# A change to a kernel

A Trainium2 kernel in Tile for eight cores. Each change is traced through the code before it is run; then its result is given, and at the end why.

## The inputs

From the reference program:

~~~python
D_MODEL = 1024
BATCH = 1
SEQ = 1024
DEPTH = 2
CTX_LEN = 256
GRID_W = 64
ROPE_THETA = 10000.0
NORM_EPS = 1e-6
RET_HEADS = 4
RET_DK = 32
RET_DV = 64
RET_CHUNK = 128
RET_WIDTH = RET_HEADS * RET_DV
MLA_HEADS = 8
MLA_Q_RANK = 384
MLA_KV_RANK = 256
MLA_NOPE = 64
MLA_ROPE = 32
MLA_DV = 64
MLA_SCALE = (MLA_NOPE + MLA_ROPE) ** -0.5
ATTN_BLOCK = 128
MLA_WIDTH = MLA_HEADS * MLA_DV
POOL_WINDOWS = (2, 4, 8, 16)
POOL_GROUP = 64
POOL_WIDTH = 4 * POOL_GROUP
MIX_WIDTH = RET_WIDTH + MLA_WIDTH + POOL_WIDTH
IN_SECTIONS = (RET_HEADS * RET_DK, RET_HEADS * RET_DK, RET_WIDTH, RET_WIDTH,
               MLA_Q_RANK, MLA_KV_RANK, MLA_ROPE, POOL_WIDTH)
IN_WIDTH = 2 * RET_HEADS * RET_DK + 2 * RET_WIDTH + MLA_Q_RANK + MLA_KV_RANK + MLA_ROPE + POOL_WIDTH
D_FF = 2816
CONV_WIDTH = 3
kernel_name = 'hybrid_ret_mla_pool_prefix_dit'
~~~

The reference program's inputs, by name, type and shape, before any split over the cores:

~~~text
x: bfloat16 [1, 1024, 1024]
c: bfloat16 [1, 1024]
ctx: bfloat16 [1, 256, 1024]
c_ctx: bfloat16 [1024]
w_mod: bfloat16 [2, 1024, 6144]
b_mod: bfloat16 [2, 6144]
norm1_g: bfloat16 [2, 1024]
w_in: bfloat16 [2, 1024, 1696]
ret_decay_f: bfloat16 [2, 4]
ret_decay_b: bfloat16 [2, 4]
mla_q_norm_g: bfloat16 [2, 384]
w_uq: bfloat16 [2, 384, 768]
mla_kv_norm_g: bfloat16 [2, 256]
w_ukv: bfloat16 [2, 256, 1024]
pool_w: bfloat16 [2, 4, 64, 64]
pool_scale: bfloat16 [2, 256]
w_out: bfloat16 [2, 1024, 1024]
norm2_g: bfloat16 [2, 1024]
w_up: bfloat16 [2, 1024, 5632]
conv_w: bfloat16 [2, 3, 5632]
conv_b: bfloat16 [2, 5632]
w_down: bfloat16 [2, 2816, 1024]
final_norm_g: bfloat16 [1024]
~~~

## The kernel

This version passes the check below. Parts that the changes do not touch are left out, as marked.

~~~python
import numpy as np
import ml_dtypes
import concourse.bass as bass
from concourse import mybir
from concourse.bass import ds
from concourse.libnrt import PhysicalAddress, get_dma_mask_from_physical, logical_to_physical_core_id
BF = mybir.dt.bfloat16
F32 = mybir.dt.float32
ALU = mybir.AluOpType
ACT = mybir.ActivationFunctionType
AX = mybir.AxisListType
GROUPS = [list(range(8))]
R8 = ("core_a", "core_b", "hbm")
P = 128
# ... lines 15 to 18 left out
NT = 160
# ... lines 20 to 43 left out
def _tables():
# ... lines 45 to 47 left out
    qc = np.zeros((P, 8, NT), np.float32)
# ... lines 49 to 55 left out
    for r in range(8):
        sl, sc = slice(128 * r, 128 * r + 128), slice(32 * r, 32 * r + 32)
# ... lines 58 to 60 left out
        hc = np.zeros((8, 16, 4, 32), np.float32)
        if r > 0:
            h[r - 1, 8:] = bl[:, 128 * r - 8:128 * r, sl].transpose(1, 0, 2)
            hc[r - 1, 8:] = bc[:, 32 * r - 8:32 * r, sc].transpose(1, 0, 2)
        if r < 7:
            h[r + 1, :8] = bl[:, 128 * r + 128:128 * r + 136, sl].transpose(1, 0, 2)
            hc[r + 1, :8] = bc[:, 32 * r + 32:32 * r + 40, sc].transpose(1, 0, 2)
        pb[r, :, 512:1024] = h.reshape(P, 512)
        pb[r, :, 1152:1280] = hc.reshape(P, 128)
# ... lines 70 to 106 left out
    cf[:, 546] = np.maximum(31 - t, 0)
    cf[:, 547] = np.minimum(t, 31)
    for h in range(4):
        cf[32 * h:32 * h + 32, 548 + h] = 1
    cf[:, 552:556] = cf[:, 548:552] * KS
    return _bf(cb), cf, _bf(pb), pf
def kernel(tc, ins, outs):
    nc = tc.nc
    out = outs[0]
    V, A, G, T, S = nc.vector, nc.scalar, nc.gpsimd, nc.tensor, nc.sync
    cbn, cfn, pbn, pfn = _tables()
    cb_d, cf_d = nc.inline_tensor(cbn, name="cb_tab"), nc.inline_tensor(cfn, name="cf_tab")
    pb_d, pf_d = nc.inline_tensor(pbn, name="pb_tab"), nc.inline_tensor(pfn, name="pf_tab")
    pid = nc.partition_id()
    sb = tc.sbuf_pool(name="sb", bufs=1)
    wp = tc.sbuf_pool(name="wp", bufs=NB)
    ps = tc.tile_pool(name="ps", bufs=8, space=bass.MemoryType.PSUM)
    with sb as sb, wp as wp, ps as ps:
        def after(inst, first, sync=False):
            first = getattr(first, "ins", first)
            kind = mybir.DependencyClass.Sync if sync else mybir.DependencyClass.NoSync
# ... lines 128 to 135 stand in the diff
        st0 = tl([32, 128], BF, "st0")
        S.dma_start(out=st0[0:8, :], in_=ins["c"][0].rearrange("(a f) -> a f", f=128))
        S.dma_start(out=st0[8:16, :], in_=ins["c_ctx"].rearrange("(a f) -> a f", f=128))
        cb = tl([P, 1584], BF, "cb")
        G.dma_start(out=cb[:, 0:128], in_=cb_d[:, 0:128])
        cf = tl([P, 556], F32, "cf")
        G.dma_start(out=cf[:], in_=cf_d[:])
        lgr = tl([P, 2, 2, 4], BF, "lgr")
        for f, nm in enumerate(("ret_decay_f", "ret_decay_b")):
            A.dma_start(out=lgr[:, :, f, :], in_=ins[nm][:, :].partition_broadcast(P))
        wm0 = tl([P, 8, 256], BF, "wm0")
        S.dma_start(out=wm0[:], in_=ins["w_mod"][0].rearrange("(k p) n -> p k n", p=P)[:, :, ds(pid * 256, 256)])
        xin = tl([P, 1024], BF, "xin")
        xcin = tl([32, 1024], BF, "xcin")
        A.dma_start(out=xin[:], in_=ins["x"][0])
        A.dma_start(out=xcin[:], in_=ins["ctx"][0])
        off = {}
        stg = [tl([P, 128], BF, f"stg{i}") for i in range(4)]
        cur = [0]
        def stage(key, ap, per, eng):
            n = ap.shape[0]
# ... lines 157 to 159 left out
            while done < n:
                i, r = divmod(cur[0], P)
                m = min(n - done, P - r)
                d_ = eng.dma_start(out=stg[i][r:r + m, :], in_=ap[done:done + m, :])
                if eng is S:
# ... lines 165 to 186 left out
        def wdma(dst, src):
            i = S.dma_start(out=dst, in_=src)
# ... lines 189 to 193 left out
        def wdma2(dst, src):
            wdma(dst[:, 0:4], src[:, 0:4])
            wdma(dst[:, 4:8], src[:, 4:8])
        def wtile():
            return wp.tile([P, 8, 512], BF, name="w", tag="w", bufs=NB)
# ... lines 199 to 244 left out
        def load_ffn(l):
            w = ins["w_up"][l].rearrange("(k p) (ab n) -> p k ab n", p=P, ab=2)
            ups = []
            for c in range(11):
                t = wp.tile([P, 8, 2, 256], BF, name="w", tag="w", bufs=NB)
# ... lines 250 to 254 left out
            for c in range(6):
                t = wp.tile([P, 4, 1024], BF, name="w", tag="w", bufs=NB)
# ... lines 257 to 262 left out
        ident = cb[:, 0:128]
# ... lines 264 to 274 left out
        pt = pa([P, 16], BF)
        T.transpose(pt[:], st0[0:16, :], ident[0:16, 0:16])
        cr = tl([P, 16], F32, "cr")
        V.tensor_copy(cr[:], pt[:])
# ... lines 279 to 285 left out
        modT = [tl([P, 48, 2], F32, f"modT{l}") for l in range(2)]
        def mod_mm(dst, wt, m0, n):
            pm = pa([P, n, 2])
# ... lines 289 to 292 left out
            V.tensor_copy(dst, pm[:])
# ... lines 294 to 296 left out
        def gather(dst, src, pat, stream=None):
            with tc.collective(replica_groups=GROUPS, shared_outs=[dst], sems=1) as c:
                inc = c.remote_dma_broadcast_einops(dst, src, remote_sem=c.sems[0], repeat=pat)
                gate.append(c.last_trigger)
                c.wait_inc(c.sems[0], inc, acquire=[dst])
        def a2a(dst, src, pat, **kw):
            with tc.collective(replica_groups=GROUPS, shared_outs=[dst], sems=1) as c:
                inc = c.remote_dma_broadcast_einops(dst, src, remote_sem=c.sems[0], rearrange=pat, **kw)
                c.wait_inc(c.sems[0], inc, acquire=[dst])
        gather(mr0[:], ms0[:], "R p m a -> S p R m a")
        xT = tl([P, 8, NT], F32, "xT")
        for k in range(8):
            pt = pa([P, NT], BF)
            T.transpose(pt[:, 0:128], xin[:, 128 * k:128 * k + 128], ident)
            T.transpose(pt[:, 128:160], xcin[:, 128 * k:128 * k + 128], ident[0:32, 0:32])
            (V.tensor_copy if k % 2 else A.copy)(xT[:, k, :], pt[:])
# ... lines 313 to 315 left out
        vT = tl([P, 4, 128], F32, "vT")
        def vec_tile(i):
            n = (126, 128, 128, 120)[i]
            pt = pa([P, 128], BF)
            T.transpose(pt[:, 0:n], stg[i][0:n, :], ident[0:n, 0:n])
            V.tensor_copy(vT[:, i, 0:n], pt[:, 0:n])
        vf = vT[:].rearrange("p a b -> p (a b)")
        def vec(key, n):
            return vf[:, off[key]:off[key] + n]
        vec_tile(0)
        V.tensor_tensor(modT[0][:, 0:16, :], mr0[:].rearrange("p r m a -> p (r m) a"),
# ... lines 327 to 346 left out
        def decay_kd(l, step=2):
            if step != 1:
                kd = tl([P, 4, 4], F32, f"kd{l}")
                for i in range(4):
                    (G if l else V).tensor_scalar(kd[:, i, :], lgh[:, l, i % 2, :], cf[:, 544 + i:545 + i], None, ALU.mult)
                decs[l] = [kd]
            if step:
                A.activation(decs[l][0][:], decs[l][0][:], ACT.Exp)
# ... lines 355 to 364 left out
        def dec_tab(l):
            D, TF, TB, TC, co, rows = decs[l][1:7]
            for dst, r, n in zip((TF, TB, TC), rows, (128, 128, 32)):
                (G if l else V).tensor_tensor(dst[:], r[:, 0:n].unsqueeze(1).to_broadcast([P, 4, n]),
# ... lines 369 to 373 left out
        def dec_e(l, h):
            if h == 0:
                es[l] = sb.tile([P, 2, 4, 128], F32, name="dtmp", tag="W", bufs=1)
            if l:
                if h < 2:
                    G.tensor_tensor(es[l][:, h], cf[:, 128 * h:128 * h + 128].unsqueeze(1).to_broadcast([P, 4, 128]),
                                    lgh[:, l, h, :].unsqueeze(2).to_broadcast([P, 4, 128]), ALU.mult)
                elif h == 2:
                    G.tensor_tensor(es[l][:, 0], es[l][:, 0], es[l][:, 1], ALU.add)
                return
            es0 = es[l][:, 0]
            V.tensor_scalar(es0[:, h, :], cf[:, 0:128], lgh[:, l, 0, h:h + 1], None, ALU.mult)
            V.scalar_tensor_tensor(es0[:, h, :], cf[:, 128:256], lgh[:, l, 1, h:h + 1], es0[:, h, :], ALU.mult, ALU.add)
# ... lines 387 to 390 left out
        hT = tl([P, 8, NT], BF, "hT")
        h2e = tl([P, 8, 164], BF, "h2e")
        K_aug = sb.tile([97, 1280], BF, name="K_aug", tag="xin", bufs=1)
        Q_aug = sb.tile([97, 1280], BF, name="Q_aug", tag="xcin", bufs=1)
# ... lines 395 to 399 left out
        ckv_all = tl([P, 2, 8, NT], BF, "ckv_all")
        kr_all = tl([32, 8, NT], BF, "kr_all")
        ea = tl([P, 2, 256], BF, "ea")
        def rstd_from(dst, psum):
            A.activation(dst, psum, ACT.Ln, bias=epsc[0:dst.shape[0], :])
            A.activation(dst, dst, ACT.Exp, scale=-0.5)
        def warm(n, rhs=None):
            if rhs is None:
                rhs = last_sq[0][:, 0:4, 0:128]
            pw = pa([P, 4, 128])
            for _ in range(n):
                T.matmul(pw[:], lhsT=ident, rhs=rhs, start=True, stop=True)
        last_sq = [None]
        lctp = [None]
        def modnorm(n, a, sh, outap, he=None, keep=0):
            sq = tl([P, 8, NT], BF, "sq")
            last_sq[0] = sq
            for q_ in range(4):
                s_ = slice(2 * q_, 2 * q_ + 2)
                if q_ == 3 or (q_ == 1 and n > 128):
                    V.tensor_tensor(sq[:, s_, 0:n], xT[:, s_, 0:n], xT[:, s_, 0:n], ALU.mult)
                else:
                    i = A.activation(sq[:, s_, 0:n], xT[:, s_, 0:n], ACT.Square)
                    if lctp[0] is not None:
                        after(i, lctp[0])
            lctp[0] = None
            pn = pa([P, NT])
            for k in range(8):
                T.matmul(pn[:, 0:n], lhsT=ones[:, 0, :], rhs=sq[:, k, 0:n], start=(k == 0), stop=(k == 7))
            if keep:
                warm(keep)
            rs = tl([P, NT], F32, "rs")
            rstd_from(rs[:, 0:n], pn[:, 0:n])
            hl = None
            if he is not None:
                for c, cols in enumerate((slice(0, 128, 127), slice(128, 160, 31))):
# ... lines 436 to 443 left out
            def rest(trigger=None):
                xn = sb.tile([P, 8, NT], F32, name="xn", tag="yT", bufs=1)
                for q_ in range(4):
                    s_ = slice(2 * q_, 2 * q_ + 2)
                    i = (G if q_ == 3 and (he is None or n == 128) else V).tensor_tensor(xn[:, s_, 0:n], xT[:, s_, 0:n], rs[:, 0:n].unsqueeze(1).to_broadcast([P, 2, n]), ALU.mult)
                    if hl is not None:
# ... lines 450 to 455 left out
                if n > 128:
                    xcn = sb.tile([P, 8, 32], F32, name="xcn", tag="ctp", bufs=1)
                    for h_ in (slice(0, 4), slice(4, 8)):
                        c_ = xcn[:, h_, :]
                        i = G.tensor_tensor(c_, xn[:, h_, 128:n], a[:, h_, 1:2].to_broadcast([P, 4, n - 128]), ALU.mult)
                        if trigger is not None:
                            after(i, trigger)
                        G.tensor_tensor(outap(h_, 1), c_, sh[:, h_, 1:2].to_broadcast([P, 4, n - 128]), ALU.add)
                return lv, la_
            return rest
        def scale_vec(l, which, key):
            a = tl([P, 8, 2], F32, f"a{which}{l}")
            s0 = 8 if which == 1 else 32
            V.tensor_scalar_add(a[:], modT[l][:, s0:s0 + 8, :], 1.0)
            V.tensor_tensor(a[:], a[:], vec(f"{key}{l}", 8).unsqueeze(2).to_broadcast([P, 8, 2]), ALU.mult)
            return a
        def mixer(l, win, sm, last):
            nq = 128 if last else 160
            wa, wb, wc, wd = win
            wuq, wukv, wpl = sm
            ENG = mybir.EngineType
            Gst = sb.tile([P, 8, 4, 64], BF, name="Gst", tag="wm0", bufs=1)
            cq_all = tl([P, 3, 8, NT], BF, "cq_all")
            shared = [ckv_all[:], kr_all[:], cq_all[:], Gst[:], ea[:]]
# ... lines 480 to 486 stand in the diff
                    T.matmul(po, lhsT=wt[:, k, c0:c0 + m], rhs=hT[:, k, 0:n], start=(k == 0), stop=(k == 7))
            def lat_sum(pt, n, nt, onesi):
                sq = tl([P, 3, NT], BF, "lsq", 2)
                A.activation(sq[:, 0:nt, 0:n], pt[:, 0:nt, 0:n], ACT.Square)
                pn = pa([P, NT])
                def rest(gkey, dst):
                    for k in range(nt):
                        T.matmul(pn[:, 0:n], lhsT=ones[:, onesi, :], rhs=sq[:, k, 0:n], start=(k == 0), stop=(k == nt - 1))
                    rs = tl([P, NT], F32, "lrs", 2)
                    rstd_from(rs[:, 0:n], pn[:, 0:n])
                    gv = vec(gkey, nt)
                    for k in range(nt):
                        V.scalar_tensor_tensor(dst[:, k, 0:n], pt[:, k, 0:n], gv[:, k:k + 1], rs[:, 0:n], ALU.mult, ALU.mult)
                return rest
            ckv, cq, kr = tl([P, 2, NT], BF, "ckv"), tl([P, 3, NT], BF, "cq"), tl([32, NT], BF, "kr")
            qk, vt = tl([P, 256], BF, "qk"), tl([P, 256], BF, "vt")
            cft, kvc = tl([P, 6, 32], BF, "cft"), tl([32, 384], BF, "kvc")
            vc = kvc[:, 128:384]
            qkT = tl([P, 2, NT], BF, "qkT")
            st = tl([P, 4, 64], BF, "st")
# ... lines 507 to 511 left out
            yB = sb.tile([P, 4, NT], BF, name="yB", tag="yT", bufs=1)
            yA = tl([P, 4, NT], BF, "yA")
            gt, ge = tl([P, 2, NT], F32, "gt"), tl([P, 2, NT], F32, "ge")
            qb = tl([P, 3, 4, NT], BF, "qb")
            def keys(lo, hi):
                pn = pa([64, 512])
# ... lines 518 to 521 left out
            def queries(r0, r1, c):
                ts_ = slice(128, 160) if c else slice(0, 128)
                qd = Qcv if c else Qv
                w_ = 32 if c else 128
                pq2 = pa([P, r1 - r0, w_])
# ... lines 527 to 534 left out
            def vals(lo, hi):
                pv = pa([P, 5, 64])
                for i in range(lo, hi):
                    for k in range(2):
                        lw = ckv_all[:, k, i, 0:128] if i < 8 else ccf[:, k, 128 * i - 1024:128 * i - 896]
                        T.matmul(pv[:, i - lo, :], lhsT=lw, rhs=wukv[:, k, 64:128], start=(k == 0), stop=(k == 1))
                A.copy(V_aug[:, lo:hi, 0:64], pv[:])
            gps = [None]
            def gate_in(m):
                if m == 0:
                    gps[0] = pa([P, 2, NT])
                proj(gps[0][:, m, 0:nq], wd, 128 * m, 128, nq)
            def gate_copy():
                A.copy(gt[:, :, 0:nq], gps[0][:, :, 0:nq])
                G.tensor_scalar(ge[:, :, 0:nq], gt[:, :, 0:nq], -80.0, None, ALU.max)
            def gate_exp(func=ACT.Exp):
                A.activation(ge[:, :, 0:nq], ge[:, :, 0:nq], func, scale=-1.0 if func is ACT.Exp else 1.0,
                             bias=onec[:] if func is ACT.Ln else 0.0)
            def gate_out():
                G.tensor_tensor(gt[:, :, 0:nq], gt[:, :, 0:nq], ge[:, :, 0:nq], ALU.mult)
            with tc.manual_schedule(engines={ENG.PE, ENG.DVE, ENG.Activation, ENG.Pool}):
                def row_max(qs_, pieces):
                    nms = tl([P, 4], F32, "nms", 4)
                    nm = tl([P, 1], BF, "nm", 4)
                    def chunk(i, lo, hi):
                        p1 = pb_([P, 512])
                        T.matmul(p1[:, 0:hi - lo], lhsT=Q_aug[0:96, qs_], rhs=K_aug[0:96, lo:hi], start=True, stop=True)
# ... lines 562 to 567 left out
                    def place():
                        pr = pa([P, 128])
                        T.matmul(pr[96:97, :], lhsT=nm[:], rhs=ident, start=True, stop=True, tile_position=(0, 96))
                        A.copy(Q_aug[96:97, qs_], pr[96:97, :])
                    return [lambda i=i, p=p: chunk(i, *p) for i, p in enumerate(pieces)], place
                tiles, cst = {}, {}
                def open_tile(r):
                    tiles[r] = row_max(slice(128 * r, 128 * r + 128), ((0, 512), (512, 1024), (1024, 1280)))
                    return tiles[r][0]
# ... lines 577 to 579 left out
                with tc.collective(replica_groups=GROUPS, shared_outs=shared, sems=3) as cc:
                    def send(dst, src, pat, sem):
                        return cc.remote_dma_broadcast_einops(dst, src, remote_sem=cc.sems[sem], repeat=pat)
                    warm(8 if l == 0 else 6)
# ... lines 584 to 586 left out
                    pk = pa([P, 2, NT])
# ... lines 588 to 590 left out
                    pkr = pa([64, NT])
                    for k in range(8):
                        T.matmul(pkr[:], lhsT=wkr[:, k, :], rhs=hT[:, k, :], start=(k == 0), stop=(k == 7))
                    if l == 0:
                        decay_kd(0)
                    V.tensor_copy(wuq[:, :, 96:112], wuq[:, :, 80:96])
                    V.tensor_copy(wuq[:, :, 112:128], wuq[:, :, 64:80])
                    kt1, kt2 = tl([32, NT], F32, "kt1"), tl([32, NT], F32, "kt2")
# ... lines 599 to 607 left out
                    pq = pa([P, 3, NT])
# ... lines 609 to 618 left out
                    if l == 0:
                        load_mod2()
                        for h in range(4):
                            dec_e(0, h)
# ... lines 623 to 629 left out
                    pl_ = pa([P, 512])
                    for k in range(8):
                        T.matmul(pl_[:], lhsT=hT[:, k, 0:128], rhs=wc[:, k, :], start=(k == 0), stop=(k == 7))
                    m0 = 1 if last else 0
                    pcf = pa([P, 4, 32])
                    for m in range(m0, 4):
                        for k in range(8):
                            T.matmul(pcf[:, m, :], lhsT=wc[:, k, 128 * m:128 * m + 128], rhs=hT[:, k, 128:160], start=(k == 0), stop=(k == 7))
# ... lines 638 to 640 left out
                    rt1, rt2 = tl([P, 8, 2, 16], F32, "rt1"), tl([P, 8, 2, 16], F32, "rt2")
                    cosb = pf[:, 0:16].unsqueeze(1).to_broadcast([P, 16, 16])
                    sinb = pf[:, 16:32].unsqueeze(1).to_broadcast([P, 8, 16])
                    V.tensor_tensor(rt1[:].rearrange("p g b f -> p (g b) f"), src.rearrange("p g b f -> p (g b) f"), cosb, ALU.mult)
                    V.tensor_tensor(rt2[:, :, 0, :], src[:, :, 1, :], sinb, ALU.mult)
                    V.tensor_tensor(rt2[:, :, 1, :], src[:, :, 0, :], sinb, ALU.mult)
                    qkv4 = qk[:].rearrange("p (g b f) -> p g b f", g=8, b=2)
                    V.tensor_tensor(qkv4[:, :, 0, :], rt1[:, :, 0, :], rt2[:, :, 0, :], ALU.subtract)
                    V.tensor_tensor(qkv4[:, :, 1, :], rt1[:, :, 1, :], rt2[:, :, 1, :], ALU.add)
                    A.copy(vt[:], pl_[:, 256:512])
                    A.copy(cft[:, m0:4], pcf[:, m0:4])
                    if not last:
                        A.copy(qkT[:, :, 128:160], pcf[:, 0:2])
                    kd = decs[l][0]
                    kw, kwc = tl([P, 2, 128], BF, "kw"), tl([32, 2, 128], BF, "kwc")
                    for f in range(2):
                        G.tensor_tensor(kw[:, f, :].rearrange("p (h d) -> p h d", h=4), qk[:, 128:256].rearrange("p (h d) -> p h d", h=4),
                                        kd[:, f, :].unsqueeze(2).to_broadcast([P, 4, 32]), ALU.mult)
                    keys(0, 512)
                    keys(512, 1024)
                    keys(1024, 1280)
# ... lines 662 to 679 stand in the diff
                    A.copy(qkT[:, :, 0:128], ptr[:])
                    ptc = pa([32, 5, 128], BF)
                    for m in range(1, nm_):
                        T.transpose(ptc[:, m - 1, :], cft[:, m, :], ident)
                    A.copy(kvc[:].rearrange("p (m f) -> p m f", m=3), ptc[:, 0:3])
                    if not last:
                        A.copy(xc[:].rearrange("p (m f) -> p m f", m=2), ptc[:, 3:5])
# ... lines 687 to 709 stand in the diff
                            hs = slice(32 * h, 32 * h + 32)
                            for f in range(2):
                                T.matmul(pst[hs, 2 * i + f, :], lhsT=kk[:, f, hs], rhs=vv[:, 64 * h:64 * h + 64], start=True, stop=True,
# ... lines 713 to 730 stand in the diff
                    for i, t_ in enumerate((TQ, TF, TB)):
                        G.tensor_tensor(qb[:, i, :, 0:128], qTb, t_[:], ALU.mult)
                    if not last:
                        qTc = qkT[:, 0, 128:160].unsqueeze(1).to_broadcast([P, 4, 32])
                        for i, t_ in enumerate((TQ[:, :, 0:32], TF[:, :, 0:32], TC[:])):
                            G.tensor_tensor(qb[:, i, :, 128:160], qTc, t_, ALU.mult)
                    cc.wait_inc(cc.sems[2], i2, acquire=[Gst[:], ea[:]])
                Ss = AD = ADc = pO = dT = pS = pd = None
                def ret_scores():
                    nonlocal AD, ADc
                    pA = pa([P, 4, 128])
                    T.matmul(pA[:], lhsT=qkT[:, 1, 0:128], rhs=qb[:, 0, :, 0:128], start=True, stop=True)
                    AD = tl([P, 4, 128], BF, "AD")
                    V.tensor_tensor(AD[:], pA[:], D[:], ALU.mult)
                    if not last:
                        pA2 = pa([32, 4, 32])
                        T.matmul(pA2[:], lhsT=qkT[:, 1, 128:160], rhs=qb[:, 0, :, 128:160], start=True, stop=True)
                        ADc = tl([32, 4, 32], BF, "ADc")
                        V.tensor_tensor(ADc[:], pA2[:], D[0:32, :, 0:32], ALU.mult)
                nk = 2 if last else 4
# ... lines 751 to 762 left out
                def ret_prefix(part):
                    nonlocal Ss, pS
                    if part == 0:
                        pS = pa([P, 4, 64])
                        Ss = tl([P, 4, 64], BF, "Ss")
                    o = slice(2, 4) if part == 2 else slice(0, 2)
                    if part < 2 or not last:
                        for r in range(8):
                            T.matmul(pS[:, o, :], lhsT=ident, rhs=W[:, r, 2 * part:2 * part + 2, :], start=(part == 0 and r == 0),
# ... lines 772 to 774 left out
                def ret_sum(heads_):
                    nonlocal pO
                    pO = pa([P, 2, NT])
                    parts = [(h, slice((h % 2) * 64, (h % 2) * 64 + 64), (0, (h % 2) * 64)) for h in range(4)]
                    seq = []
                    for h, o, tp in parts:
                        po, hs = pO[o, h // 2, 0:128], slice(64 * h, 64 * h + 64)
                        seq += [(po, vt[:, hs], AD[:, h, :], tp), (po, Ss[:, 0, :], qb[:, 1, h, 0:128], tp), (po, Ss[:, 1, :], qb[:, 2, h, 0:128], tp)]
                        if not last:
                            po = pO[o, h // 2, 128:160]
                            seq += [(po, Ss[:, 2, :], qb[:, 1, h, 128:160], tp), (po, Ss[:, 3, :], qb[:, 2, h, 128:160], tp)]
                    if not last:
                        for h, o, tp in parts:
                            seq.append((pO[o, h // 2, 128:160], vc[:, 64 * h:64 * h + 64], ADc[:, h, :], tp))
                    halves(seq)
                osq, ors = tl([P, 2, NT], BF, "osq"), tl([P, 2, NT], F32, "ors")
                def ret_sq():
                    A.activation(osq[:, :, 0:nq], pO[:, :, 0:nq], ACT.Square)
                def ret_norm():
                    pn2 = pa([P, 2, NT])
# ... lines 795 to 797 left out
                def ret_out():
                    V.tensor_tensor(ors[:, :, 0:nq], ors[:, :, 0:nq], gt[:, :, 0:nq], ALU.mult)
                    V.tensor_tensor(yB[:, 0:2, 0:nq], pO[:, :, 0:nq], ors[:, :, 0:nq], ALU.mult)
                def pool_in(gs_):
                    nonlocal dT
                    pd = pa([P, 2, NT])
                    parts = [(g, slice((g % 2) * 64, (g % 2) * 64 + 64), (0, (g % 2) * 64), slice(64 * g, 64 * g + 64)) for g in range(4)]
                    seq = []
                    for g, o, tp, gs in parts:
                        seq.append((pd[o, g // 2, 0:128], xp[:, gs], pb[:, 128 * g:128 * g + 128], tp))
                        seq.append((pd[o, g // 2, 0:128], ea[:, 0, gs], pb[:, 512 + 128 * g:640 + 128 * g], tp))
                        if not last:
                            seq.append((pd[o, g // 2, 128:160], ea[:, 1, gs], pb[:, 1152 + 32 * g:1184 + 32 * g], tp))
                    if not last:
                        for g, o, tp, gs in parts:
                            seq.append((pd[o, g // 2, 128:160], xc[:, gs], pb[0:32, 1024 + 32 * g:1056 + 32 * g], tp))
                    halves(seq)
                    dT = tl([P, 2, NT], BF, "dT")
                    A.copy(dT[:, :, 0:nq], pd[:, :, 0:nq])
                def pool_out():
                    py = pa([P, 2, NT])
                    for i in range(2):
                        T.matmul(py[:, i, 0:nq], lhsT=wpl[:, i, :], rhs=dT[:, i, 0:nq], start=True, stop=True)
                    for i in range(2):
                        A.activation(yB[:, 2 + i, 0:nq], py[:, i, 0:nq], ACT.Copy, scale=vec(f"pl{l}", 2)[:, i:i + 1])
# ... lines 823 to 832 stand in the diff
                            pts[kp] = tl([P, 2, 256], BF, "pT", 4)
# ... lines 834 to 840 stand in the diff
                                        kt = 2 * kp + i
                                        T.matmul(pts["pv"][:, qi, :], lhsT=pts[kp][:, i, 128 * qi:128 * qi + 128], rhs=V_aug[:, kt, 0:65],
                                                 start=(kt == 0 and qi == 0), stop=(kt == 9), skip_group_check=True)
                                return
                            for i in range(2):
                                n_ = 2 * kp + i
                                T.matmul(pts["pv"][:], lhsT=V_aug[:, kts[n_], :], rhs=pts[kp][:, i, :],
                                         start=(n_ == 0), stop=(n_ == len(kts) - 1))
                        def recip():
                            pts["rc"] = tl([64, 256], F32, "rc", 2)
                            A.activation(pts["rc"][:], pts["pv"][64:128, :], ACT.Ln)
                            A.activation(pts["rc"][:], pts["rc"][:], ACT.Exp, scale=-1.0)
                        def norm(g):
                            rcl = tl([P, 2], F32, "rcl", 2)
                            V.reciprocal(rcl[:], pts["pv"][:, :, 64])
                            V.tensor_tensor(ysend[:, 2 * g:2 * g + 2, :], pts["pv"][:, :, 0:64], rcl[:].unsqueeze(2).to_broadcast([P, 2, 64]), ALU.mult)
                        def finish():
                            V.tensor_tensor(dst, pts["pv"][0:64, :], pts["rc"][:], ALU.mult)
                        return scores, values, recip, finish, norm
                    def mod_send():
                        return cc.remote_dma_broadcast_einops(mr1[:], ms1[:], remote_sem=cc.sems[2], repeat="R p m a -> S p R m a")
# ... lines 862 to 868 stand in the diff
                        def ctx_send():
                            hc[3]()
                            cst["inc"] = cc.remote_dma_broadcast_einops(ycr[:], ycs[:], remote_sem=cc.sems[1],
                                                                        rearrange="R (a p) S t -> S (R p) a t", sizes={"a": 4})
                    plan, first = {}, {}
                    def at(t, *ops):
                        plan.setdefault(t, []).extend(ops)
                    for j in range(3, 18):
                        t = (j - 3) * 14 // 15
                        first[t] = first.get(t, []) + [chunks[j]]
                        if j % 3 == 2:
                            at(t + 1, tiles[j // 3 + 2][1])
# ... lines 881 to 890 stand in the diff
                    at(12, gate_exp)
                    at(13, gate_out)
                    at(5, lambda: pool_in((0, 1)))
                    at(7, pool_out)
                    for i in range(3):
                        at(8 + i, lambda i=i: ret_prefix(i))
                    if not last:
# ... lines 898 to 913 stand in the diff
                        if m == 0:
# ... lines 915 to 926 stand in the diff
                            heads[t // 5][0](t % 5)
                        if t >= 2:
                            g = (t - 2) // 5
                            heads[g][1]((t - 2) % 5)
                            if (t - 2) % 5 == 4:
                                heads[g][4](g)
# ... lines 933 to 946 stand in the diff
                        G.tensor_copy(yA[:, :, 128:160], ycr[:])
# ... lines 948 to 954 stand in the diff
                if not last:
                    mod_add(modT[0][:, 16:48, :], mr1, "bm0", 16, 4)
                if l == 0:
                    dec_end(1)
                for m in range(8):
                    for k in range(4):
                        T.matmul(op[m][:, 0:nq], lhsT=wo[0][:, k, 128 * m:128 * m + 128], rhs=yA[:, k, 0:nq], start=False, stop=(k == 3),
                                 skip_group_check=True)
                ctp = tl([P, 8, 32], F32, "ctp")
                for ms in ((0, 1), (2,), (3,), (4,), (5,), (6,), (7,)):
                    for m in ms:
                        V.scalar_tensor_tensor(xT[:, m, 0:128], op[m][:, 0:128], modT[l][:, 16 + m, 0:1], xT[:, m, 0:128], ALU.mult, ALU.add)
                    if not last:
                        for m in ms:
                            lctp[0] = A.activation(ctp[:, m, :], op[m][:, 128:160], ACT.Copy, scale=modT[l][:, 16 + m, 1:2])
                if not last:
                    for m in (0, 4):
                        V.tensor_tensor(xT[:, m:m + 4, 128:160], xT[:, m:m + 4, 128:160], ctp[:, m:m + 4, :], ALU.add)
                if l == 0:
                    mod_rest_mm()
        def layer(l, win, sm, last):
            nq = 128 if last else 160
            mixer(l, win, sm, last)
            a2 = scale_vec(l, 2, "n2")
            he = tl([P, 8, 4], BF, "he")
            norm_rest = modnorm(nq, a2, modT[l][:, 24:32, :], lambda k, c: h2e[:, k, 131:163] if c else h2e[:, k, 1:129], he, 8 if l == 0 else 6)
            with tc.collective(replica_groups=GROUPS, shared_outs=[HB[:]] + ([mr2[:]] if l == 0 else []), sems=2 if l == 0 else 1) as cc:
                i0 = cc.remote_dma_broadcast_einops(HB[:, 1:9], he[:], remote_sem=cc.sems[0], repeat="R p k e -> S p R k e")
                ends = norm_rest(cc.last_trigger)
# ... lines 984 to 987 left out
            if l == 0:
                mod_add(modT[1][:], mr2, "bm1", 0, 6)
            V.tensor_copy(h2e[:, :, 0:1], HB[:, ds(pid, 1), :, 1:2].rearrange("p o k e -> p (o k) e"))
            lastc = V.tensor_copy(h2e[:, :, 129:130], HB[:, ds(pid + 2, 1), :, 0:1].rearrange("p o k e -> p (o k) e"))
            if not last:
                V.tensor_copy(h2e[:, :, 130:131], HB[:, ds(pid, 1), :, 3:4].rearrange("p o k e -> p (o k) e"))
                lastc = V.tensor_copy(h2e[:, :, 163:164], HB[:, ds(pid + 2, 1), :, 2:3].rearrange("p o k e -> p (o k) e"))
            ne_ = 130 if last else 164
            no = ne_ - 2
            after(A.preload_act_table_set("silu_and_others"), ends[1])
            ups, dns = ffns[l]
            act = sb.tile([P, 22, 162], BF, name="act", tag="cq_all", bufs=1)
            cbv = vec(f"cb{l}", 44)
            cwv = [vec(f"cw{3 * l + k}", 44) for k in range(3)]
            for j in range(22):
                wt = ups[j // 2]
                cv = []
                for ab in range(2):
                    pu = (pb_ if (2 * j + ab) % 8 in (2, 5, 7) else pa)([P, 164])
# ... lines 1007 to 1018 left out
            if last:
                pts = [pb_([P, 4, 128], BF) for _ in range(2)]
                pn = pb_([P, 1])
            for m in range(8):
                po = pa([P, 162])
# ... lines 1024 to 1026 left out
                V.scalar_tensor_tensor(xT[:, m, 0:128], po[:, 0:128], modT[l][:, 40 + m, 0:1], xT[:, m, 0:128], ALU.mult, ALU.add)
                if last:
                    if m == 0:
                        ym = sb.tile([P, 8, 128], BF, name="ym", tag="hT", bufs=1)
                        sqm = sb.tile([P, 8, 128], BF, name="sqm", tag="sq", bufs=1)
                    A.activation(ym[:, m, :], xT[:, m, 0:128], ACT.Copy, scale=vec("fn0", 8)[:, m:m + 1])
                    V.tensor_tensor(sqm[:, m, :], xT[:, m, 0:128], xT[:, m, 0:128], ALU.mult)
                else:
                    V.scalar_tensor_tensor(xT[:, m, 128:160], po[:, 130:162], modT[l][:, 40 + m, 1:2], xT[:, m, 128:160], ALU.mult, ALU.add)
            after(A.preload_act_table_set("natural_log_exp_and_others"), lsilu)
            if last:
                for m in range(8):
                    T.transpose(pts[m // 4][:, m % 4, :], ym[:, m, :], ident)
                for m in range(8):
                    T.matmul(pn[:], lhsT=sqm[:, m, :], rhs=ones[:, 0, 0:1], start=(m == 0), stop=(m == 7), skip_group_check=True)
                return pts, pn
# ... lines 1043 to 1061 left out
        def mod_rest_mm():
            pm = pa([P, 6, 2])
# ... lines 1064 to 1068 left out
        def mod_add(dst, src, key, m0, n):
            V.tensor_tensor(dst.rearrange("p (r m) a -> p r m a", r=8), src[:],
                            vec(key, 48)[:, m0:m0 + 8 * n].rearrange("p (r m) -> p r m", r=8).unsqueeze(3).to_broadcast([P, 8, n, 2]), ALU.add)
        layer(0, wins[0], sms[0], False)
        pts, pn = layer(1, wins[1], sms[1], True)
        rs = tl([P, 1], F32, "rsf")
        rstd_from(rs[:], pn[:])
        ob = [sb.tile([P, 512], BF, name=f"ob{i}", tag=("xcin", "xin")[i], bufs=1) for i in range(2)]
        oall = [ffns[1][0][7 + i][:].rearrange("p r a b -> p r (a b)") for i in range(2)]
        A.activation(ob[0][:], pts[0][:].rearrange("p a b -> p (a b)"), ACT.Copy, scale=rs[:, 0:1])
        V.tensor_scalar(ob[1][:], pts[1][:].rearrange("p a b -> p (a b)"), rs[:, 0:1], None, ALU.mult)
        with tc.collective(replica_groups=GROUPS, shared_outs=oall, sems=2) as cc:
            for arm in tc.SwitchCoreId([mybir.EngineType.Pool]):
# ... lines 1082 to 1087 left out
                dst = PhysicalAddress.from_phys(phys(0))
                for i in range(2):
                    cc.remote_dma(oall[i][:, rank, :], ob[i][:], remote_sem=cc.sems[i], pid=dst.pnc, routing_id=dst.rid,
# ... lines 1091 to 1096 left out
~~~

## The check

Each version is built for the chip and then run in the instruction-level simulator with its race detector on. The run must end, and the outputs must be finite and agree with the reference within bounds. A version can fail by a data race, a semaphore race, a deadlock, NaN or inf, wrong values, a read of memory that it has not written, or a refusal by the build. The simulator fills memory that was never written with NaN and refuses most reads of bytes that still belong to an earlier tile. Tile gives a tile its slot at its first write; tiles of one tag take their slots in the order in which the code first writes them, while other ready work may be reordered; a deadlock over slots is found when the kernel is built. The race detector takes semaphore waits and drains, with what follows from them, as order. Queue order serves between TensorE's matmuls and transposes, except in the row-tile case below; on another engine it does not order a compute instruction's write after an earlier compute instruction's read, whatever the distance. It also counts as data races, when nothing orders them, two engines on one PSUM bank and 32-partition quadrant, reads included; two matmuls from different row tiles of one tiling mode into one bank and quadrant; and two Pool instructions in which different Q7 cores both read or both write the same 16 partitions, the cores being counted from each operand's start partition. A wait on an engine's compute instruction covers its earlier compute instructions. Most reads of SBUF or PSUM bytes last written under another tensor's name are refused, padding included.

## Change 1, to the kernel above

~~~diff
--- before.py
+++ after.py
@@ -128,8 +128,12 @@
             tc.add_manual_dep(inst.ins, first.name, mybir.DependencyInfo(kind, mybir.DependencyReason.DATA), reason="order")
         def tl(shape, dt, name, bufs=None):
             return sb.tile(shape, dt, name=name, tag=name, bufs=bufs or 1)
-        def pa(shape, dt=F32):
-            return ps.tile(shape, dt, name="pa", tag="a", bufs=5)
+        turn = [0, False]
+        def pa(shape, dt=F32, tag=None):
+            if tag is None:
+                tag = "a" if turn[1] else "asasv"[turn[0] % 5]
+                turn[0] += not turn[1]
+            return ps.tile(shape, dt, name="pa", tag=tag, bufs={"a": 2, "s": 2, "v": 1}[tag])
         def pb_(shape, dt=F32):
             return ps.tile(shape, dt, name="pb_", tag="b", bufs=3)
         A.preload_act_table_set("natural_log_exp_and_others")
@@ -480,7 +484,7 @@
             if l == 0:
                 decay_prelim()
             a1 = scale_vec(l, 1, "n1")
-            ends = modnorm(160, a1, modT[l][:, 0:8, :], lambda k, c: hT[:, k, 128 * c:128 + 32 * c])()
+            ends = modnorm(160, a1, modT[l][:, 0:8, :], lambda k, c: hT[:, k, 128 * c:128 + 32 * c], keep=7 if l else 0)()
             wkr = tl([P, 8, 64], BF, "wkr")
             def proj(po, wt, c0, m, n):
                 for k in range(8):
@@ -662,18 +666,21 @@
                     queries(0, 4, 0)
                     queries(4, 8, 0)
                     run(open_tile(0))
+                    t1 = open_tile(1)
+                    ne = 1 if last else 2
+                    nm_ = 4 if last else 6
                     pp = pa([P, 256])
                     for k in range(8):
                         T.matmul(pp[:], lhsT=hT[:, k, 0:128], rhs=wd[:, k, 256:512], start=(k == 0), stop=(k == 7))
                     A.copy(xp[:], pp[:])
-                    ne = 1 if last else 2
-                    nm_ = 4 if last else 6
                     if not last:
                         pcx = pa([P, 2, 32])
                         for m in range(2):
                             for k in range(8):
                                 T.matmul(pcx[:, m, :], lhsT=wd[:, k, 256 + 128 * m:384 + 128 * m], rhs=hT[:, k, 128:160], start=(k == 0), stop=(k == 7))
                         A.copy(cft[:, 4:6], pcx[:])
+                    t1[0]()
+                    t1[1]()
                     ptr = pa([P, 2, 128], BF)
                     T.transpose(ptr[:, 0, :], qk[:, 0:128], ident)
                     T.transpose(ptr[:, 1, :], qk[:, 128:256], ident)
@@ -687,23 +694,19 @@
                     for f in range(2):
                         G.tensor_tensor(kwc[:, f, :].rearrange("p (h d) -> p h d", h=4), kvc[:, 0:128].rearrange("p (h d) -> p h d", h=4),
                                         kd[0:32, 2 + f, :].unsqueeze(2).to_broadcast([32, 4, 32]), ALU.mult)
-                    t1 = open_tile(1)
-                    t1[0]()
-                    if last:
-                        gate_in(0)
+                    t1[2]()
+                    tiles[0][1]()
+                    vals(0, 5)
+                    chunks = []
+                    for r in range(2, 8):
+                        chunks += open_tile(r)
+                    chunks[0]()
                     pe = pa([16, 2, 256])
                     T.matmul(pe[:, 0, :], lhsT=sel, rhs=xp[:], start=True, stop=True)
                     if not last:
                         T.matmul(pe[:, 1, :], lhsT=selc, rhs=xc[:], start=True, stop=True)
                     A.copy(ed[:, 0:ne], pe[:, 0:ne])
                     i2 = send(ea[:, 0:ne, :], ed[:, 0:ne, :], "R p a f -> S (R p) a f", 2)
-                    t1[1]()
-                    vals(0, 5)
-                    t1[2]()
-                    tiles[0][1]()
-                    if last:
-                        gate_in(1)
-                        gate_copy()
                     pst = pa([P, 4, 64])
                     for i, (kk, vv) in enumerate(((kw, vt), (kwc, vc))):
                         for h in range(4):
@@ -713,18 +716,14 @@
                                          tile_position=(0, 32 * h))
                     A.copy(st[:], pst[:])
                     i2 += send(Gst[:], st[:], "R p a f -> S p R a f", 2)
+                    chunks[1]()
+                    tiles[1][1]()
                     vals(5, 10)
                     if l == 0:
                         gate.append(cc.last_trigger)
                         load_rest()
-                    chunks = []
-                    for r in range(2, 8):
-                        chunks += open_tile(r)
-                    chunks[0]()
-                    chunks[1]()
                     if l == 0:
                         mod_mm(ms1[:], wms[1], 0, 4)
-                    tiles[1][1]()
                     chunks[2]()
                     D, TF, TB, TC, co = decs[l][1:6]
                     qTb = qkT[:, 0, 0:128].unsqueeze(1).to_broadcast([P, 4, 128])
@@ -823,10 +822,11 @@
                 ycr = tl([P, 4, 32], BF, "ycr")
                 ysend, yr = tl([P, 8, 64], BF, "ysend"), tl([P, 8, 64], BF, "yr")
                 with tc.collective(replica_groups=GROUPS, shared_outs=[yr[:]] + ([] if last else [ycr[:]]) + ([] if last or l else [mr1[:]]), sems=1 if last else 3) as cc:
-                    def attend(qs_, kts, dst):
+                    pvt = [None]
+                    def attend(qs_, kts, dst, slot=None):
                         pts = {}
                         def scores(kp):
-                            p2 = pa([P, 2, 256])
+                            p2 = pa([P, 2, 256], tag="s")
                             for i in range(2):
                                 kt = kts[2 * kp + i]
                                 T.matmul(p2[:, i, :], lhsT=K_aug[:, 128 * kt:128 * kt + 128], rhs=Q_aug[:, qs_], start=True, stop=True)
@@ -834,7 +834,12 @@
                             A.activation(pts[kp][:], p2[:], ACT.Exp, scale=SCALE)
                         def values(kp):
                             if kp == 0:
-                                pts["pv"] = pa([P, 256] if dst is not None else [P, 2, 65])
+                                if dst is not None:
+                                    pts["pv"] = pa([P, 256])
+                                elif slot == 0:
+                                    pvt[0] = pa([P, 3, 2, 65], tag="v")
+                                if dst is None:
+                                    pts["pv"] = pvt[0][:, slot % 3]
                             if dst is None:
                                 for i in range(2):
                                     for qi in range(2):
@@ -862,7 +867,8 @@
                     if l == 0:
                         cst["mod"] = mod_send()
                     weigh()
-                    heads = [attend(slice(256 * g, 256 * g + 256), list(range(10)), None) for g in range(4)]
+                    turn[1] = True
+                    heads = [attend(slice(256 * g, 256 * g + 256), list(range(10)), None, g) for g in range(4)]
                     if not last:
                         ycs = tl([64, 8, 32], BF, "ycs")
                         hc = attend(slice(1024, 1280), [8, 9], ycs[:].rearrange("p s t -> p (s t)"))
@@ -881,10 +887,9 @@
                     at(1, tiles[2][1])
                     if not last:
                         at(1, lambda: queries(0, 8, 1))
-                    if not last:
-                        at(1, lambda: gate_in(0))
-                        at(2, lambda: gate_in(1))
-                        at(3, gate_copy)
+                    at(1, lambda: gate_in(0))
+                    at(2, lambda: gate_in(1))
+                    at(3, gate_copy)
                     at(4, ret_scores)
                     at(10, gate_exp)
                     at(11, lambda: gate_exp(ACT.Ln))
@@ -898,16 +903,16 @@
                         ct = [row_max(slice(1024 + 128 * j, 1152 + 128 * j), ((1024, 1280),)) for j in range(2)]
                         at(10, *ct[0][0], *ct[1][0])
                         at(11, ct[0][1], ct[1][1])
-                        at(13, lambda: hc[0](0))
-                        at(15, lambda: hc[1](0), hc[2])
-                        at(16, ctx_send)
-                    at(12, lambda: ret_sum((0, 1)), ret_sq)
-                    at(14, ret_norm)
-                    at(16, ret_out)
+                        at(12, lambda: hc[0](0))
+                        at(13, lambda: hc[1](0), hc[2])
+                        at(14, ctx_send)
+                    at(14, lambda: ret_sum((0, 1)), ret_sq)
+                    at(15, ret_norm)
+                    at(17, ret_out)
                     if l == 0:
-                        at(13, lambda: decay_kd(1, 0))
+                        at(14, lambda: decay_kd(1, 0))
                         for h in range(4):
-                            at(13, lambda h=h: dec_e(1, h))
+                            at(14, lambda h=h: dec_e(1, h))
                     wo = wouts[l]
                     op = [None] * 8
                     def out_part(m):
@@ -915,12 +920,12 @@
                             b_ = pb_([P, 2, NT])
                             op[0], op[1] = b_[:, 0, :], b_[:, 1, :]
                         elif m > 1:
-                            op[m] = (pb_ if m < 4 else pa)([P, NT])
+                            op[m] = pb_([P, NT]) if m < 4 else pa([P, NT], tag="as"[m % 2])
                         for n_, k in enumerate((6, 7, 4, 5)):
                             T.matmul(op[m][:, 0:nq], lhsT=wo[1][:, k - 4, 128 * m:128 * m + 128], rhs=yB[:, k - 4, 0:nq],
                                      start=(n_ == 0 and m != 1), stop=False, skip_group_check=True)
                     for m in range(4):
-                        at(18 + m if m else 17, lambda m=m: out_part(m))
+                        at(18 + m if m else 18, lambda m=m: out_part(m))
                     for t in range(22):
                         run(first.get(t, []))
                         if t < 20:
@@ -933,14 +938,20 @@
                         run(plan.get(t, []))
                     i0 = cc.remote_dma_broadcast_einops(yr[:], ysend[:], remote_sem=cc.sems[0], rearrange="R p S f -> S p R f")
                     if l == 0:
-                        for i in range(1, 4):
-                            vec_tile(i)
                         decay_kd(1, 1)
                         dec_rows(1)
                         dec_tab(1)
                     for m in range(4, 8):
                         out_part(m)
-                    warm(4)
+                    if l == 0:
+                        pt = pa([P, 3, 128], BF, tag="v")
+                        for i in range(1, 4):
+                            T.transpose(pt[:, i - 1, :], stg[i][:], ident)
+                        V.tensor_copy(vT[:, 1:4, :], pt[:])
+                    pw = pa([P, 4, 128], tag="v")
+                    for _ in range(2 if l == 0 else 4):
+                        T.matmul(pw[:], lhsT=ident, rhs=last_sq[0][:, 0:4, 0:128], start=True, stop=True)
+                    turn[1] = False
                     if not last:
                         cc.wait_inc(cc.sems[2], cst["mod"], acquire=[mr1[:]])
                         cc.wait_inc(cc.sems[1], cst["inc"], acquire=[ycr[:]])
@@ -948,7 +959,7 @@
                     cc.wait_inc(cc.sems[0], i0, acquire=[yr[:]])
                 yr2 = tl([P, 4, 8, 16], BF, "yr2")
                 V.tensor_copy(yr2[:], yr[:].rearrange("p r (a f) -> p a r f", a=4))
-                ptm = pa([P, 4, 128], BF)
+                ptm = pa([P, 4, 128], BF, tag="v")
                 for a_ in range(4):
                     T.transpose(ptm[:, a_, :], yr2[:, a_].rearrange("p r f -> p (r f)"), ident)
                 V.tensor_copy(yA[:, :, 0:128], ptm[:])
~~~

### Trace

1. Hunks in order.
 - `pa` now takes a tag: "a" has 2 slots, "s" 2 and "v" 1, with "b" 3. The default rotates through "asasv", or stays at "a" while `turn[1]` is set.
 - `modnorm` of the mixer gets `keep=7` for layer 1.
 - `open_tile(1)` and its chunks move earlier, and so do `tiles[0][1]()`, `vals(0, 5)` and the first two chunks of tile 2. The layer 1 `gate_in` calls leave the prelude.
 - `attend` takes a `slot`. Its scores use tag "s". The four heads share one tile `[P, 3, 2, 65]` of tag "v".
 - `turn[1] = True` is set before the head loop.
 - In the plan, gates run in both layers at 1 to 3, the context attention at 12 to 14, and `ret_sum`, `ret_norm`, `ret_out` at 14, 15, 17.
 - `out_part` 4 to 7 takes tags "as"[m % 2], and `out_part(0)` moves from 17 to 18.
 - After the loop, the `vec_tile` calls for i = 1..3 become three full transposes into one "v" tile and one copy. `warm` becomes a "v" tile. `turn[1]` is cleared, and `ptm` takes "v".

2. PSUM size. 2 + 2 + 1 + 3 slots make 8 banks, the same count as 5 + 3. The Trainium skill gives 8 banks of 2 KiB per partition. The `pvt` tile is 3·2·65·4 = 1560 bytes, `pw` is 4·128·4 = 2048, and the new `pt` is 3·128·2 = 768. Each fits one bank.

3. Does one head's `start=True` spoil another head in the shared "v" bank? Head g runs values at t = 5g+2 to 5g+6, and `heads[g][4](g)` runs at t = 5g+6. Head 0 finishes and is read at t = 6; head 1 starts at t = 7, clearing bits over the whole bank but not data. Its `qi == 1` matmul then finds clear bits and overwrites, and later kt add. For head 3, `slot % 3` is 0, reused at t = 17, long after `norm(0)`. No two heads accumulate at once, so `(t - 2) // 5` closes this.

4. VectorE reads in `norm(g)` while TensorE begins head g+1 in that same bank: is that a collision? Both touch one Tile tile, and Tile serialises two engines on one bank within a tensor. The reader is issued first, so the matmul waits.

5. Slots of "a" in the loop, two available.
 - t = 1: `tiles[2][1]` (released by its copy), `queries`, then `gps` opened. t = 2: the place of tile 3 takes the other slot, then `gate_in(1)`. t = 3: `gate_copy` reads `gps`.
 - t = 4: `pA` and `pA2`, each consumed by a VectorE multiply issued at once. t = 8 to 10: `pS` holds one; the place at t = 8 uses the other.
 - t = 13: the context `pv` takes one. t = 14: the plan order is the place of tile 7, `ctx_send` (whose `hc[3]` reads `pv`), then `ret_sum` opening `pO`. t = 15: `pn2` takes the second. t = 17: `ret_out` reads `pO`.
 At each point the holder's reader is issued earlier than the request that needs its slot, so no cycle shows.

6. Tag "s": scores at each t < 20 use one slot and Exp frees it; `hc[0](0)` at t = 12 adds one more in turn. Two slots suffice.

7. `out_part`: m = 0, 1 share a "b" bank and m = 2, 3 take the other two. Then m = 4..7 take a, s, a, s, filling both tags, and only "v" is free until the `xT` updates. `pt`, `pw` and `ptm` all ask for "v", each with its last use before the next. `dec_end(1)` falls in that window and its body is left out; whether it asks for PSUM is not shown.

8. The moved prelude: `t1` and tile 2 need `queries(0, 4, 0)` and all three `keys`, which still precede them. `chunks[0..2]` still run once each, so the loop's `range(3, 18)` is right. `tiles[1][1]()` follows `t1[2]()`, so its maxima are complete. The layer 1 gates now run at t = 1 to 3, before `gate_exp` at t = 10.

9. The batched transposes. The old reader was
 `n = (126, 128, 128, 120)[i]` and `T.transpose(pt[:, 0:n], stg[i][0:n, :], ident[0:n, 0:n])`.
 The new one is `T.transpose(pt[:, i - 1, :], stg[i][:], ident)` for i = 1, 2, 3. Tiles 1 and 2 held 128 rows, so they read the same as before. Tile 3 now reads rows 0 to 127 where 120 were read.

10. Who writes rows 120 to 127 of `stg[3]`? The visible writer is `eng.dma_start(out=stg[i][r:r + m, :], ...)` in `stage`, row by row from `cur`. Count the keys with their row counts: bm 2·48 = 96, n1 and n2 4·8 = 32, cb 2·44 = 88, cw 6·44 = 264, pl 2·2 = 4, fn0 8, and latent gains 2·(2+3) = 10. The sum is 502, and 126 + 128 + 128 + 120 is also 502. So staged data ends at row 119 of tile 3, and the old counts are exactly the rows written.

11. Could something else fill those eight rows? `stg` is created with its own tag per i, no printed line memsets it, and no hunk adds a writer. Lines 157 to 159 and 165 to 186 are left out and might hold one, but the careful 126 and 120 in `vec_tile` would then be needless. On the printed lines the rows are never written.

12. Does it matter that columns 120 to 127 of the result are unused? The transpose is a TensorE instruction whose input is all 128 partitions, so the read itself covers 8 × 128 unwritten bf16 elements, filled with NaN. The Trainium skill describes a transpose as a matmul against identity, under which NaN times 0 would spread to the other columns too. In any case `V.tensor_copy(vT[:, 1:4, :], pt[:])` would read the NaN in `pt`. The unwritten read comes first, and it is certain in layer 0 on every schedule.

13. The rest of that hunk: `vec("pl0", 2)` is used at t = 7, before these tiles load, as it was before the change, so it must lie in tile 0. `decay_kd(1, 1)` reads no `vec`; the bodies of `dec_rows` and `dec_tab` are left out.

14. Ranking. The read of `stg[3]` rows 120 to 127 is certain unless an unseen line fills them. A slot cycle through unseen users of the rotating tags is only possible. The forecast is a refused read of never-written memory, with NaN as the next likeliest label for the same fault.

Verdict before the run: it reads memory that it has not written, or goes out of bounds (chance of passing: 12 in 100).

### Result

The version produced NaN or inf.

~~~text
concourse.bass_interp.WorkerFailure: Worker process crashed during simulation: 1 (exit code 1), 2 (exit code 1), 3 (exit code 1), 4 (exit code 1), 5 (exit code 1), 6 (exit code 1), 7 (exit code 1), 8 (exit code 1)
Worker 1 raised bass_rust.NonfiniteError: pa_1362 has 1024 nan elements, 2.083333333333333%
(The other workers' errors are in this exception's `raised`, and on stderr.)
~~~

## Trying a fix

Steps 9 to 12 found it. `pa_1362` is the new `pt`, 128·3·128 = 49152 elements. Its 1024 NaN, 2.083 %, are 8·128: rows 120 to 127 of `stg[3]`, transposed. Transpose and copy can both stop at row 120.

~~~diff
--- before.py
+++ after.py
@@ -947,6 +947,7 @@
                         pt = pa([P, 3, 128], BF, tag="v")
                         for i in range(1, 4):
-                            T.transpose(pt[:, i - 1, :], stg[i][:], ident)
-                        V.tensor_copy(vT[:, 1:4, :], pt[:])
+                            n = (126, 128, 128, 120)[i]
+                            T.transpose(pt[:, i - 1, 0:n], stg[i][0:n, :], ident[0:n, 0:n])
+                        V.tensor_copy(vf[:, 128:504], pt[:].rearrange("p a b -> p (a b)")[:, 0:376])
                     pw = pa([P, 4, 128], tag="v")
                     for _ in range(2 if l == 0 else 4):
~~~

The transposes read only staged rows, and the copy takes 128 + 128 + 120 = 376 written columns to the same places of `vT`, ending at 504 as before. Bank, tag and slot order stay. The build already accepted the slot order. What remains is a race or wrong value in the moved prelude, the shared "v" bank or layer 1, which the early stop may have hidden; the trace gives no sign of one. Chance of passing: 82 in 100.

The patched version passed the check.

The run confirms that stopping the transposes and the copy at row 120 suffices for the check; the patched version was not run on a chip. It cures the fault: the eight rows are no longer read. It adds no order and gives up nothing of the change, since the three transposes still share one "v" tile and one copy. No run tested the moved prelude or the new PSUM tags alone. No other printed place needs mending.

## Why change 1 failed

A transpose reads every row of its input slice, whether or not its output columns are used later, and by the check's stated rule never-written memory holds NaN. Before the change `n = (126, 128, 128, 120)[i]` bounded the read, the identity and the copy together, so neither unwritten rows nor unwritten PSUM columns were touched. Whether leftover bytes in those rows would stay within their own columns on a chip is not shown here (not run).

The trace in hindsight. The cause was right, found in steps 9 to 11, but the named outcome was not: step 14's "a refused read of never-written memory" did not occur; NaN was reported in `pt`, the tile that the transposes write. Step 12's "NaN times 0 would spread to the other columns too" is false for this run: spreading would fill the third block, 128 × 128 = 16384 elements, far more than the message counts. Step 10's sum of 502 recounts correctly, though it and step 11 rest on left-out staging lines; the result settles that doubt, since the count fits exactly 8 unwritten rows. The patched version keeps the new PSUM tags, so the slot-cycle doubt of steps 7 and 14 closes for the check.

To carry over. When a change drops or widens a bound on a read, such as `n = (126, 128, 128, 120)[i]`, check that every element now read has been written, even where the extra outputs are never used.
